# A change to a kernel

A Trainium2 kernel in Tile. Each change is traced through the code before it is run; then its result is given, and at the end why.

## The inputs

From the reference program:

~~~python
D_MODEL = 1024
BATCH = 1
SEQ = 1024
DEPTH = 1
D_FF = 2816
SSM_WIDTH = 512
SSM_GROUP = 16
SSM_GROUPS = SSM_WIDTH // SSM_GROUP
SSM_STATE = 64
DT_MIN = 1e-3
DT_MAX = 1e-1
ATT_HEADS = 8
ATT_HEAD_DIM = 64
ATT_WIDTH = ATT_HEADS * ATT_HEAD_DIM
GRID_W = 64
WIN_H = 8
WIN_W = 16
IN_COLS = SSM_WIDTH + 3 * ATT_WIDTH + 2 * D_MODEL
SPLITS = (SSM_WIDTH,
          SSM_WIDTH + ATT_WIDTH,
          SSM_WIDTH + 2 * ATT_WIDTH,
          SSM_WIDTH + 3 * ATT_WIDTH,
          SSM_WIDTH + 3 * ATT_WIDTH + D_MODEL)
EPS = 1e-6
NEG_INF = -1e30
kernel_name = "hybrid_s5_natten_macaron_encoder"
~~~

The reference program's inputs, by name, type and shape:

~~~text
x: float32 [1, 1024, 1024]
ffn1_norm: float32 [1, 1024]
ffn1_w_gate: float32 [1, 1024, 2816]
ffn1_w_up: float32 [1, 1024, 2816]
ffn1_w_down: float32 [1, 2816, 1024]
mix_norm: float32 [1, 1024]
w_in: float32 [1, 1024, 4096]
ssm_a_re_fwd: float32 [1, 32, 64]
ssm_a_im_fwd: float32 [1, 32, 64]
ssm_log_dt_fwd: float32 [1, 32]
ssm_b_re_fwd: float32 [1, 32, 64, 16]
ssm_b_im_fwd: float32 [1, 32, 64, 16]
ssm_c_re_fwd: float32 [1, 32, 16, 64]
ssm_c_im_fwd: float32 [1, 32, 16, 64]
ssm_a_re_bwd: float32 [1, 32, 64]
ssm_a_im_bwd: float32 [1, 32, 64]
ssm_log_dt_bwd: float32 [1, 32]
ssm_b_re_bwd: float32 [1, 32, 64, 16]
ssm_b_im_bwd: float32 [1, 32, 64, 16]
ssm_c_re_bwd: float32 [1, 32, 16, 64]
ssm_c_im_bwd: float32 [1, 32, 16, 64]
ssm_d: float32 [1, 512]
ssm_w_glu: float32 [1, 512, 512]
ssm_b_glu: float32 [1, 512]
att_rpb: float32 [1, 8, 15, 31]
w_branch_ssm: float32 [1, 512, 1024]
w_branch_att: float32 [1, 512, 1024]
w_out: float32 [1, 1024, 1024]
ffn2_norm: float32 [1, 1024]
ffn2_w_gate: float32 [1, 1024, 2816]
ffn2_w_up: float32 [1, 1024, 2816]
ffn2_w_down: float32 [1, 2816, 1024]
final_norm: float32 [1024]
~~~

## The kernel

This version passes the check below. Parts that the changes do not touch are left out, as marked.

~~~python
import itertools
import math
import concourse.bass as bass
import concourse.tile as tile
from concourse import mybir
F32 = mybir.dt.float32
F32R = mybir.dt.float32r
I32 = mybir.dt.int32
AF = mybir.ActivationFunctionType
ALU = mybir.AluOpType
PSUM = bass.MemoryType.PSUM
DRAM = bass.MemoryType.DRAM
P = 128
KD = 8
NT = 1024
HALF = 512
NF = 22
EPS = 1e-6
BIG = 1e30
G1, GM, G2, GF, DS, BG = 0, 8, 16, 24, 32, 36
NVEC = 40
WHOLE = slice(0, HALF)
# ... lines 23 to 29 stand in the diff
def hs(half):
    return slice(half * HALF, half * HALF + HALF)
RAWS, PARTS = 4, 8
FILLED, ACT, TAIL = 7, 26, 3
NP = NF // 2
FIRST = (1, 2, 6, 7, 5, 4, 3)
THEN = (1, 6, 2, 7, 5, 4, 3)
class Weights:
    def __init__(self, nc, pool):
        self.nc, self.pool = nc, pool
        self.raws, self.loaded, self.live = [], 0, 0
        self.units, self.split, self.at = [], 0, 0
        self.tiles, self.parts, self.pairs, self.jobs = {}, {}, {}, {}
        self.steps = []
    def plan(self, src):
        self.units.append(("u", len(self.raws)))
        self.raws.append(src)
    def plan_half(self, src):
        self.units.append(("h", len(self.raws)))
        self.raws.append(src)
    def plan_pairs(self, pairs, order, later=None):
        for p, q in order:
            if p not in self.pairs:
                self.pairs[p] = {"raw": len(self.raws)}
                self.raws.extend(pairs[p])
# ... lines 55 to 67 left out
    def load(self, upto):
        while self.loaded < min(upto, len(self.raws)) and self.live < RAWS:
            src = self.raws[self.loaded]
            n = src.shape[1]
            raw = self.pool.tile([P, 1024], F32, tag="wr", name="wr", bufs=RAWS)
            self.nc.sync.dma_start(out=raw[:, :n], in_=src)
            self.tiles[self.loaded] = raw
# ... lines 75 to 79 left out
    def blocks(self, p):
        st = self.pairs[p]
        if "S" in st:
            return
        i = st["raw"]
# ... lines 85 to 87 left out
        s3, s2, s4 = (self.spool.tile([P, HALF], F32, tag="ws4", name="ws", bufs=6) for _ in range(3))
# ... lines 89 to 92 left out
    def step(self, n=1):
        for _ in range(min(n, len(self.steps))):
            self.steps.pop(0)()
    def prepare_one(self):
        nc, u = self.nc, self.units[self.split]
        if u[0] == "u":
            i = u[1]
            self.load(i + 1)
            raw = self.tiles[i]
            n = self.raws[i].shape[1]
            hi, lo = (self.pool.tile([P, 1024], F32R, tag="wp", name="wp", bufs=PARTS) for _ in (0, 1))
            cuts = [0, P, n] if self.split < 2 else [0, n]
            for a, b in zip(cuts, cuts[1:]):
                nc.scalar.copy(hi[:, a:b], raw[:, a:b])
                nc.vector.tensor_tensor(
                    out=lo[:, a:b], in0=raw[:, a:b], in1=hi[:, a:b].bitcast(F32), op=ALU.subtract
# ... lines 109 to 111 left out
        else:
            if u[0] == "h":
                i = u[1]
                self.load(i + 1)
                src = self.tiles[i][:, :HALF]
            else:
# ... lines 118 to 120 left out
                src = st["S"][q]
# ... lines 122 to 125 left out
            nc.scalar.copy(hi, src)
            nc.vector.tensor_tensor(out=lo, in0=src, in1=hi.bitcast(F32), op=ALU.subtract)
# ... lines 128 to 130 left out
            else:
                for i, left in st["left"].items():
                    if q in left:
                        left.remove(q)
                        if not left:
                            self.drop(st["raw"] + i)
        if self.split in self.jobs:
            self.job(*self.jobs.pop(self.split))
        self.split += 1
        self.load(len(self.raws))
        if u[0] == "p":
            for v in self.units[self.split : self.split + 4]:
                if v[0] == "p" and self.loaded >= self.pairs[v[1]]["raw"] + 2:
# ... lines 144 to 146 left out
    def prepare(self, upto):
        while self.split < min(upto, len(self.units)):
            self.prepare_one()
# ... lines 150 to 155 left out
    def next(self, ahead=2):
        if ahead is not None:
            self.prepare(self.at + 1 + ahead)
        got = self.parts.pop(self.at)
        self.at += 1
        return got
class Body:
# ... lines 163 to 171 left out
    def square_add(self, st, h, eng=None, sl=WHOLE):
# ... lines 173 to 189 left out
    def rstd(self, st, half, then=None, n=HALF, keep=True, at=0):
# ... lines 191 to 194 left out
        new = lambda x: self.const.tile([P, 8], F32, tag=x, name=x, bufs=2)
# ... lines 196 to 216 left out
        lo = pool.tile([P, HALF], F32R, tag=tag, name="ul", bufs=n)
# ... lines 218 to 236 left out
    def normed(self, h, gcol, u, place):
# ... lines 238 to 241 left out
        def done(d, half):
# ... lines 243 to 250 left out
    def passes(self, banks, w, cols, xh, xl, ks, halves=(0, 1), first=True, last=True):
        wh, wl = w
        n = len(ks)
        for part, xs in ((wh, (xh, xl)), (wl, (xh,))):
            for i, k in enumerate(ks):
                for j, x in enumerate(xs):
                    for half in halves:
                        st = first and part is wh and i == 0 and j == 0
                        sp = last and part is wl and i == n - 1
                        self.mm(banks[half], part[:, cols(i)], x[k][half], st, sp)
                        yield
    def run(self, gen):
        for _ in gen:
            pass
    def plan_ffn(self, W, name, wg, wu, wd, plain):
# ... lines 266 to 279 left out
        src = {
# ... lines 281 to 371 left out
    def work(self, n=1):
        for _ in range(min(n, len(self.todo))):
            self.todo.pop(0)()
    def gate_up_plain(self, f, uh, ul, after):
        W = self.W
        col = lambda i: slice(i * P, i * P + P)
        wg, wu = W.next(1), W.next(1)
        got = []
        for half in (0, 1):
            g, u = {half: self.bank()}, {half: self.bank()}
            for k in range(KD):
                for banks, w in ((g, wg), (u, wu)):
                    self.run(self.passes(banks, w, lambda i: col(k), uh, ul, [k], (half,), k == 0, k == KD - 1))
# ... lines 385 to 398 left out
    def gate_up(self, plain, after):
        nc, W = self.nc, self.W
        fs = range(plain, NF)
        order = [(f, q) for q in FIRST for f in fs[:2]] + [(f, q) for f in fs[2:] for q in THEN]
        st = {f: {} for f in fs}
        bank_of = {1: "a", 2: "a", 6: "b", 7: "b", 4: "b", 5: "c", 3: "c"}
        add = lambda o, u, v: nc.vector.tensor_tensor(out=o, in0=u, in1=v, op=ALU.add)
        new = lambda n: self.tmp.tile([P, HALF], F32, tag="act", name=n, bufs=ACT)
        for n, (f, q) in enumerate(order):
            s = st[f]
            wh, wl = W.next(None)
# ... lines 410 to 422 left out
            if q == 1:
                s["t"] = new("t")
                nc.scalar.copy(s["t"], ps)
            elif q == 6:
                s["u"] = new("u")
                add(s["u"], s["t"], ps)
            elif q == 7:
                s["v"] = new("v")
# ... lines 431 to 447 left out
    def feed(self, steps, plain, others={}):
        rest = {2: ("T3",), 4: ("t1",), 5: ("T1", "t4"), 7: ("T4",), 9: ("B22",)}
        last = 7 * (NF - plain) - 1
        def after(n):
            self.poke()
            for x in rest.get(n, ()):
# ... lines 454 to 463 left out
    def down_load(self, n):
        raw, parts = self.early
        if n < 7 * NP and n not in raw and n not in parts:
            raw[n] = self.tmp.tile([P, HALF], F32, tag="act", name="ar", bufs=ACT)
            self.nc.sync.dma_start(out=raw[n], in_=self.tq[THEN[n // NP] - 1, n % NP])
    def down_split(self, n):
        raw, parts = self.early
        if n < 7 * NP and n not in parts:
# ... lines 472 to 478 stand in the diff
        def load():
            if loads:
                k, half = loads.pop(0)
                nc.sync.dma_start(out=h[k][half], in_=src[k][:, hs(half)])
        blocks = {
            1: (((0, 1), (1, 0), (1, 1)), False), 6: (((0, 1),), False), 2: (((0, 0),), True),
            7: (((1, 1),), False), 5: (((1, 1),), True), 4: (((1, 0),), True),
        }
        banks, todo = {}, self.todo
# ... lines 488 to 494 left out
        def add(i, row, half, bank, ends, sl=WHOLE):
            t, c = h[4 * row + i][half][:, sl], (0.5, -0.5)[row]
            nc.vector.scalar_tensor_tensor(out=t, in0=bank[:, sl], scalar=c, in1=t, op0=ALU.mult, op1=ALU.add)
            if ends:
                done(4 * row + i, half, sl)
        work = self.work
        at = 0
        for q in THEN:
            first = q in (1, 6, 5)
            key = {1: 0, 2: 0, 6: 1, 7: 1, 4: 1, 5: 0, 3: 0}[q]
            if first:
                banks[key] = [self.bank() for _ in range(4)]
            mine = banks[key]
            for p in range(NP - TAIL * (q == 3)):
                for n in range(at + 1, at + 5):
                    self.down_load(n)
                w = W.next(3)
                x = parts.pop(at)
                for i in range(4):
                    product(w, x, i, mine[i], WHOLE, first and p == 0, p == NP - 1, not first)
                for n in (at + 1, at + 2):
                    self.down_split(n)
# ... lines 517 to 522 stand in the diff
                into, ends = blocks[q]
                for row, half in into:
                    for i in range(4):
                        todo.append(lambda i=i, row=row, half=half, mine=mine, ends=ends: add(i, row, half, mine[i], ends))
        last = range(at, at + TAIL)
        units = [W.next(1 if n == at + TAIL - 1 else 2) for n in last]
# ... lines 529 to 533 left out
        for j, sl in enumerate(spans):
            for i in range(4):
                for n in last:
                    product(units[n - at], parts[n], i, mine[i], sl, False, n == last[-1], True)
                while ended:
                    add(*ended.pop(0))
                ended.append((i, 0, 1, mine[i], True, sl))
                work()
                self.poke()
# ... lines 543 to 557 stand in the diff
            return out
        def ts(x, s1, op0, s2=None, op1=None, out=None):
            out = new() if out is None else out
            if op1 is None:
                nc.vector.tensor_scalar(out=out, in0=x, scalar1=s1, scalar2=None, op0=op0)
            else:
                nc.vector.tensor_scalar(out=out, in0=x, scalar1=s1, scalar2=s2, op0=op0, op1=op1)
            return out
        def stt(x, s, y, op0, op1, out=None):
            out = new() if out is None else out
            nc.vector.scalar_tensor_tensor(out=out, in0=x, scalar=s, in1=y, op0=op0, op1=op1)
            return out
        MAGIC = 12582912.0
        def nearest(x, scale):
            n = ts(x, scale, ALU.mult, MAGIC, ALU.add)
            return ts(n, MAGIC, ALU.subtract, out=n)
# ... lines 574 to 694 stand in the diff
        bc = pool.tile([P, 8, 64], F32, name="bc", bufs=1)
        nc.sync.dma_start(out=bc, in_=self.a["ssm_bc"][:, gs, :])
# ... lines 697 to 703 stand in the diff
        br, bi, cr, ci = (blocks(bc[:, :, 16 * i : 16 * i + 16]) for i in range(4))
        nc.gpsimd.memset(pad, 0.0)
        for o, x, y, op in ((bs[:, :, 1], br, bi, ALU.subtract), (bs[:, :, 2], bi, br, ALU.add)):
            m(o, x, fr, ALU.mult)
            m(t, y, fi, ALU.mult)
            m(o, o, t, op)
        for o, x, sign in ((bs[:, :, 0], bs[:, :, 2], -1.0), (cs[:, :, 0], cr, 1.0), (cs[:, :, 1], ci, -1.0), (cs[:, :, 2], cr, -1.0)):
            nc.scalar.activation(out=o, in_=x, func=AF.Copy, scale=sign)
        for d in (0, 1):
# ... lines 713 to 719 stand in the diff
        yield
# ... lines 721 to 733 stand in the diff
        bs, cs, pad = self.quads[b // 4]
# ... lines 735 to 747 stand in the diff
            m(f(t), power(1), row(y), ALU.mult)
            flat = lambda v: v.rearrange("p c g s k -> p (c g s k)")
            m(flat(o), flat(o), flat(t), ALU.add)
    def ssm_table(self, b):
        nc, pool, st = self.nc, self.ssm, self.ss[b]
        m = lambda o, x, y, op: nc.vector.tensor_tensor(out=o, in0=x, in1=y, op=op)
        if b % 4 == 0:
# ... lines 755 to 757 left out
            gs = slice(2 * b, 2 * b + 8)
            for i in range(7):
                n = 1 << i
                sh = [P, 2, 8, n]
                old, new = tab[:, :, :, 0:n], tab[:, :, :, n : 2 * n]
                y = pool.tile([P, 2, 8, 64], F32, tag="ty", name="ty", bufs=1)[:, :, :, 0:n]
                m(new, old, self.cosines[:, i, gs].unsqueeze(1).unsqueeze(3).to_broadcast(sh), ALU.mult)
                m(y, old[:, ::-1], self.sines[:, i, :, gs].unsqueeze(3).to_broadcast(sh), ALU.mult)
                m(new, new, y, ALU.add)
        st["tab"] = (self.tab, slice(2 * (b % 4), 2 * (b % 4) + 2))
    def ssm_operands(self, b):
        nc, pool, st = self.nc, self.ssm, self.ss[b]
        ps = self.bank()
        for c in (0, 1):
            for g in (0, 1):
                o = (2 * c + g) * P
                nc.tensor.transpose(ps[:, o : o + P], st["le"][:, c, g].rearrange("p s c -> p (s c)"), self.ident)
        let = pool.tile([P, 2, 2, P], F32, tag="let", name="let", bufs=2)
        nc.scalar.copy(let.rearrange("p a b c -> p (a b c)"), ps)
# ... lines 777 to 787 left out
        o = pool.tile([32, 2, P], F32, tag="ko", name="ko", bufs=1)
        nc.scalar.copy(o.rearrange("p g c -> p (g c)"), ps)
        rows = self.rows[2 * b : 2 * b + 2].rearrange("g c n -> c g n")
        nc.scalar.dma_start(out=rows[:, :, P:RL], in_=o[0:16, :, 0:112])
        nc.scalar.dma_start(out=rows[:, :, 0:112], in_=o[16:32, :, 16:P])
    def ssm_loads(self, b):
# ... lines 794 to 805 stand in the diff
        for c in (0, 1):
            for g in (0, 1):
                self.mm(ps[:, c, g], st["let"][:, c, g], st["u"][:, g])
        e = pool.tile([P, 2, 2, P], F32, tag="ev", name="ev", bufs=1)
        nc.scalar.copy(e[0:64], ps[0:64])
        nc.scalar.copy(e[64:128].rearrange("p c g j -> p (c g) j"), ps[64:128].rearrange("p c g j -> p (c g) j")[:, :, ::-1])
        st["e"] = e
    def rotate(self, x, st):
        nc, pool = self.nc, self.ssm
        tab, gs = st["tab"]
        c = tab[:, 0, gs, :].rearrange("p g j -> p (g j)")
        s = tab[:, 1, gs, :].rearrange("p g j -> p (g j)")
# ... lines 818 to 820 left out
        nc.vector.tensor_tensor(out=ta, in0=xx, in1=c.unsqueeze(1).to_broadcast([P, 2, 2 * P]), op=ALU.mult)
        nc.vector.tensor_tensor(out=tb, in0=xx, in1=s.unsqueeze(1).to_broadcast([P, 2, 2 * P]), op=ALU.mult)
        return ta, tb
    def ssm_scan(self, b):
        nc, pool, st = self.nc, self.ssm, self.ss[b]
        ta, tb = self.rotate(st["e"], st)
        yield
# ... lines 828 to 830 left out
        nc.vector.tensor_tensor(out=f(w[:, 1]), in0=ta[:, 1], in1=tb[:, 0], op=ALU.subtract)
        for c in (0, 1):
            for g in (0, 1):
                r = self.rho[:, 2 * b + g : 2 * b + g + 1].to_broadcast([P, P])
# ... lines 835 to 838 left out
        yield
# ... lines 840 to 842 left out
        for c, op in ((0, ALU.subtract), (1, ALU.add)):
# ... lines 844 to 846 left out
        nc.scalar.copy(s2[0:64, :, 1:P], x2[0:64, :, 0 : P - 1])
        nc.scalar.copy(s2[64:128, :, P - 2 :: -1], x2[64:128, :, 0 : P - 1])
        st["s"] = s
    def ssm_leave(self, b):
        nc, pool, st = self.nc, self.ssm, self.ss.pop(b)
# ... lines 852 to 857 left out
        y = pool.tile([P, 2, P], F32, tag="sy", name="sy", bufs=1)
        nc.scalar.copy(y.rearrange("p g j -> p (g j)"), ps)
# ... lines 860 to 862 left out
    def ssm_steps(self):
        self.sx = self.ssm.tile([P, 2, 2, P], F32, name="sx", bufs=1)
        self.nc.vector.memset(self.sx, 0.0)
        self.quads = {}
        quad = [self.ssm_quad(q) for q in range(4)]
        next(quad[0])
        for n in range(NB + 5):
            if 0 <= n - 3 < NB:
                self.ssm_loads(n - 3)
            if 0 <= n - 4 < NB:
                self.ssm_enter(n - 4)
            yield
            scan = self.ssm_scan(n - 4) if 0 <= n - 4 < NB else iter(())
            next(scan, None)
            yield
            if 0 <= n - 5 < NB:
                self.ssm_leave(n - 5)
            yield
            next(scan, None)
            yield
            next(scan, None)
            if 0 <= n - 2 < NB:
                self.ssm_operands(n - 2)
            if n == 1:
                next(quad[0])
            if n % 2 and n // 4 < 3:
                next(quad[n // 4 + 1])
            yield
            if 0 <= n - 3 < NB:
                self.ssm_table(n - 3)
            if n == 0 or (n % 4 == 2 and n // 4 < 3):
                next(quad[(n + 2) // 4])
            yield
            if n < NB:
                self.ssm_wide(n)
            yield
    def plan_mix(self, W):
# ... lines 900 to 906 left out
        for hp in range(4):
            W.plan(a["w_in"][4 + hp])
            W.plan(a["w_in"][8 + hp])
        for i in range(4):
            W.plan(a["w_glu"][i])
        for i in range(8):
# ... lines 913 to 925 stand in the diff
                nc.vector.tensor_tensor(
                    out=zv[:, 4 * half : 4 * half + 4], in0=src[:, :, ::-1], in1=rs[:, :, ::-1], op=ALU.mult
                )
            for b in range(4):
                for g in (0, 1):
                    o = 32 * b + 16 * g
                    nc.sync.dma_start(
                        out=self.zs[4 * c + b].rearrange("(s c) g j -> g c s j", s=8)[g],
                        in_=z[o : o + 16].rearrange("p (s j) -> p s j", s=8),
                    )
        for c in range(4):
            w = W.next()
            banks = {}
# ... lines 939 to 945 stand in the diff
                while self.later:
# ... lines 947 to 955 stand in the diff
            w = W.next()
# ... lines 957 to 965 stand in the diff
            banks = [self.bank() for _ in range(4)]
            for q in range(4):
                wh, wl = W.next()
                for part, xs in ((wh, u), (wl, u[:1])):
                    for i in (0, 1):
                        k = 2 * q + i
                        for j, x in enumerate(xs):
                            for t in range(4):
                                self.mm(
                                    banks[t], x[k][half][:, t * P : t * P + P], part[:, i * HALF : i * HALF + HALF],
                                    k == 0 and j == 0 and part is wh, k == KD - 1 and part is wl,
                                )
                                yield
            for t in range(4):
                v = self.big.tile([P, HALF], F32, tag="b", name="V")
                nc.scalar.activation(out=v, in_=banks[t], func=AF.Copy, scale=self.rt[half][:, 2 * t : 2 * t + 1])
                V.append(v)
    def heads(self, u):
        nc, W = self.nc, self.W
        box = {}
        def queries_keys(hp, own, stage):
            got = []
            for which in (0, 1):
                w = W.next()
                banks = [self.bank(), self.bank()]
                if hp == 3 and which:
                    for k in range(KD):
                        yield from self.passes(
                            banks, w, lambda i: slice(k * P, k * P + P), *u, [k], (0, 1), k == 0, k == KD - 1
                        )
                else:
                    yield from self.passes(banks, w, lambda i: slice(i * P, i * P + P), *u, range(KD))
                place = (self.big, "b", None) if own else (self.mix, "qk", 8)
                new = lambda: place[0].tile([P, HALF], F32R, tag=place[1], name="qk", bufs=place[2])
                hi, lo = ([new(), new()] for _ in (0, 1))
                scale = 1.0 if which else -0.125
                for half in (0, 1):
                    t = stage.tile([P, HALF], F32, tag="st", name="qt", bufs=4)
                    nc.vector.tensor_tensor(out=t, in0=banks[half], in1=self.rs[half], op=ALU.mult)
                    nc.scalar.activation(out=hi[half], in_=t, func=AF.Copy, scale=scale)
                    nc.vector.scalar_tensor_tensor(
                        out=lo[half], in0=t, scalar=scale, in1=hi[half].bitcast(F32), op0=ALU.mult, op1=ALU.subtract
# ... lines 1008 to 1011 left out
    def attend(self, V, queries_keys, box, y, s, at):
        nc, pool = self.nc, self.mix
        bm = self.bm
        def fill(n):
            for _ in range(n):
                if next(filler, "end") == "end" and not jobs and not loaded:
                    next(ahead, None)
        def window(c):
            return max(c - 1, 0), min(c + 1, 7)
        def scores(hp, c):
# ... lines 1022 to 1025 left out
            for half in (0, 1):
                a, b = max(lo, 4 * half), min(hi, 4 * half + 3)
                kk = slice((a - 4 * half) * P, (b - 4 * half + 1) * P)
                for i, (x, y) in enumerate(((qh, kh), (ql, kh), (qh, kl)) if a <= b else ()):
# ... lines 1030 to 1055 left out
        def turn(c, s):
# ... lines 1057 to 1062 left out
            nc.scalar.copy(pt[:, : n * P], ps[:, : n * P])
            return pt
        out = {}
        def values(hp, c, pt):
            lo, hi = window(c)
            half = c // 4
            if c % 4 == 0:
                out["ps"] = self.bank()
            ps = out["ps"]
            for i in range(lo, hi + 1):
                for e in (0, 1):
                    o = ps[64 * e : 64 * e + 64, (c % 4) * P : (c % 4) * P + P]
                    d = slice((2 * hp + e) * 64, (2 * hp + e) * 64 + 64)
                    self.mm(o, V[i][:, d], pt[e][:, (i - lo) * P : (i - lo + 1) * P], i == lo, i == hi)
            if c % 4 == 3 and hp < 3:
                t = pool.tile([P, HALF], F32, tag="yh", name="yh", bufs=2)
                nc.vector.tensor_copy(t, ps)
                nc.sync.dma_start(out=self.ya[hp, :, hs(half)], in_=t)
            elif c % 4 == 3:
                hi, lo = (self.big.tile([P, HALF], F32R, tag="b", name="at") for _ in (0, 1))
                self.split(hi, lo, ps)
                at[0][3][half], at[1][3][half] = hi, lo
# ... lines 1085 to 1088 left out
        end = len(items)
# ... lines 1090 to 1123 left out
    def bias(self, h):
        nc, pool = self.nc, self.pre
        raw = pool.tile([P, 384], F32, tag="raw", name="raw", bufs=1)
        src = self.a["rpb"][h]
# ... lines 1128 to 1141 left out
    def gelu(self):
        nc = self.nc
        view = lambda x: x.rearrange("p (t r c) -> p c t r", t=4, r=16)
# ... lines 1145 to 1174 left out
    def glu(self, y, held):
        nc, W = self.nc, self.W
        for d in range(4):
            w = W.next()
            banks = [self.bank(), self.bank()]
# ... lines 1180 to 1186 left out
        for d, half, _ in held:
# ... lines 1188 to 1203 left out
        for i, (d, half, g) in enumerate(held):
# ... lines 1205 to 1211 left out
        t = pool.tile([P, HALF], F32, tag="st", name="ft", bufs=4)
# ... lines 1213 to 1215 left out
        (out, _, i, half, scale), t = got
        nc = self.nc
        hi, lo = (self.big.tile([P, HALF], F32R, tag="b", name="fp") for _ in (0, 1))
# ... lines 1219 to 1223 left out
    def merge_ahead(self, a):
        W = self.W
        ahead, ba = self.ahead = [W.next(), W.next(1)], {}
        for d in (0, 1):
            banks = [self.bank(), self.bank()]
            col = lambda i: slice((4 + i) * P, (5 + i) * P)
# ... lines 1230 to 1232 left out
    def merge(self, s, a):
        nc, W = self.nc, self.W
# ... lines 1235 to 1253 left out
        def product(x, w, o, half, ks=range(4), ps=None):
            banks = {half: ps or self.bank()}
            col = lambda i: slice((o + ks[i]) * P, (o + ks[i]) * P + P)
# ... lines 1257 to 1260 left out
        for _ in range(5):
            load()
        for _ in range(4):
# ... lines 1264 to 1293 left out
    def project(self, m, h, done):
        nc, W = self.nc, self.W
        for half in (0, 1):
            for d in range(KD):
                w = W.next()
                ps = {half: self.bank()}
                self.run(self.passes(ps, w, lambda i: slice(i * P, i * P + P), *m, range(KD), (half,)))
                self.poke()
                nc.vector.tensor_tensor(out=h[d][half], in0=h[d][half], in1=ps[half], op=ALU.add)
                done(d, half)
    def build(self):
        nc, tc, a = self.nc, self.tc, self.a
        pool = lambda name, bufs=1, **kw: tc.tile_pool(name=name, bufs=bufs, **kw)
        with pool("const") as const, pool("w", 3) as wp, pool("big", 48) as big, pool("dram", space=DRAM) as dram, pool(
            "psum", 8, space=PSUM
        ) as psum, tc.manual_schedule():
            self.const, self.big, self.psum = const, big, psum
            self.later, self.todo, self.rs, self.rt = [], [], {}, {}
            self.W = W = Weights(nc, wp)
            scratch = lambda name, shape: dram.tile(shape, F32, name=name)
            self.zs = scratch("zs", [NB, P, 2, P])
            self.ys = scratch("ys", [4 * P, NT])
            self.rows = scratch("rows", [NG, 16, RL])
            self.k0s = scratch("k0s", [4, P, P])
            self.gs = scratch("gs", [16, P, NT])
            self.ya = scratch("ya", [4, P, NT])
            self.sd = scratch("sd", [4, P, NT])
            self.hd = scratch("hd", [KD, P, NT])
            self.tq = scratch("tq", [7, NP, P, HALF])
            self.sums = {i: scratch(f"sums{i}", [4, NP, P, HALF]) for i in (1, 2)}
            self.hm = scratch("hm", [KD, P, NT])
# ... lines 1325 to 1327 left out
            h = [self.pair(F32, "h") for _ in range(KD)]
            self.vecs = const.tile([P, NVEC], F32, name="vecs")
            nc.sync.dma_start(out=self.vecs, in_=a["vecs"])
            for k in range(KD):
                nc.sync.dma_start(out=h[k][0], in_=a["x"][k][:, hs(0)])
                if k < 2:
                    W.load(k + 1)
            for k in range(KD):
                nc.sync.dma_start(out=h[k][1], in_=a["x"][k][:, hs(1)])
# ... lines 1337 to 1339 left out
            nc.vector.memset(self.ones, 1.0 / NT)
            self.eps = const.tile([P, 1], F32, name="eps")
            nc.vector.memset(self.eps, EPS)
            um = self.new_u()
            with pool("ffn1", 2) as self.tmp:
# ... lines 1345 to 1355 left out
                for k in range(KD):
                    self.enter(h, k, 0, G1, u, big, "b")
                    if k < 2:
                        W.prepare(k + 1)
                    square(k, 0)
                add_up(0)
                for k in range(KD):
                    self.enter(h, k, 1, G1, u, big, "b")
                for k in range(KD):
                    square(k, 1)
                W.prepare(4)
# ... lines 1367 to 1369 left out
                def after1(n):
# ... lines 1371 to 1374 left out
                    if n == KD:
                        W.prepare(6)
                        self.evac_plain(*held.pop(0))
                        self.evac_plain(*held.pop(0))
                def after2(n):
                    if n == 4:
                        self.evac_plain(*held.pop(0))
                        self.evac_plain(*held.pop(0))
# ... lines 1383 to 1399 left out
                more = {6: "B11", 8: "ahead", 12: "B21"}
                held += self.gate_up_plain(2, *u, after2)
                W.fill(FILLED)
                steps["T2"]()
                self.feed(steps, 3, {0: lambda: self.evac_plain(*held.pop(0)), 3: lambda: self.evac_plain(*held.pop(0))})
                h2 = [self.pair(F32, "h") for _ in range(KD)]
                mix_done = self.normed(h2, GM, um, ((big, "b"), (big, "b")))
# ... lines 1407 to 1427 stand in the diff
                self.mask = self.pre.tile([P, 2, 384], F32, name="mask")
                nc.sync.dma_start(out=self.mask, in_=a["mask"])
                with pool("glu") as self.tmp:
                    queries_keys, box = self.heads(um)
                    g = self.gelu()
                    next(g)
                    self.bias(0)
                    self.bias(1)
                    rest = itertools.chain(rest, queries_keys(0, True, self.tmp))
                    for n, _ in enumerate(rest):
                        if n > GELU[0] and n % GELU[1] == 0:
                            next(g, None)
                    self.run(g)
                with pool("mix") as self.mix:
                    self.attend(V, queries_keys, box, yp, s, at)
            with pool("ffn2", 2) as self.tmp:
                W.spool = self.tmp
                m = self.merge(s, at)
                x = [self.pair(F32, "h2") for _ in range(KD)]
                for half in (0, 1):
                    for k in range(KD):
                        nc.sync.dma_start(out=x[k][half], in_=self.hd[k][:, hs(half)])
                sums = [{}, {}]
                steps = self.combine(x, G2)
                def entered(d, half):
                    self.square_add(sums[half], x[d][half], nc.vector)
                    nc.sync.dma_start(out=self.hm[d][:, hs(half)], in_=x[d][half])
# ... lines 1455 to 1468 left out
                h = [self.pair(F32, "h3") for _ in range(KD)]
                spans = [(0, WHOLE), (1, slice(0, 256)), (1, slice(256, HALF))]
                sts, ended = [{}, {}], [0, 0, 0]
                last = len(spans) - 1
                def finish(at, rs):
                    half, sl = spans[at]
                    n = sl.stop - sl.start
                    def leave(k):
                        t = h[k][half][:, sl]
                        if at == last:
# ... lines 1479 to 1485 left out
                        eng = nc.scalar if at == last and k % 2 else nc.sync
                        eng.dma_start(out=self.out[k][:, o + sl.start : o + sl.stop], in_=t)
                    for k in range(KD):
                        if at:
# ... lines 1490 to 1492 left out
                def done2(d, half, sl):
                    t = h[d][half][:, sl]
                    at = spans.index((half, sl)) if (half, sl) in spans else None
                    self.square_add(sts[half], t, nc.vector, sl)
                    for i in range(len(spans)) if at is None else (at,):
                        if spans[i][0] == half:
                            ended[i] += 1
                            if i < last:
                                tt = h[d][half][:, spans[i][1]]
                                nc.scalar.activation(out=tt, in_=tt, func=AF.Copy, scale=self.vecs[:, GF + d : GF + d + 1])
                    if at is not None and ended[at] == KD:
                        then = lambda rs: finish(at, rs)
                        self.defer(
                            2, lambda: self.rstd(sts[half], half, then, sl.stop - sl.start, at < last, sl.start)
                        )
                self.feed_down(h, self.hm, done2, [sl for _, sl in spans[1:]])
                while self.later:
                    self.poke()
def layout(inputs):
# ... lines 1512 to 1519 left out
    a["x"] = c(x.reshape(KD, P, NT))
# ... lines 1521 to 1530 left out
    col = lambda v: v.reshape(-1, P).T
    a["vecs"] = c(
        np.concatenate(
            [col(f[n]) for n in ("ffn1_norm", "mix_norm", "ffn2_norm", "final_norm", "ssm_d", "ssm_b_glu")], axis=1
# ... lines 1535 to 1540 left out
    cs = [
# ... lines 1542 to 1545 left out
    flat = np.zeros((8, 520), r.dtype)
# ... lines 1547 to 1574 left out
~~~

## The check

Each version is built for the chip and then run in the instruction-level simulator with its race detector on. The run must end, and the outputs must be finite and agree with the reference within bounds. A version can fail by a data race, a semaphore race, a deadlock, NaN or inf, wrong values, a read of memory that it has not written, or a refusal by the build. The simulator fills memory that was never written with NaN and refuses most reads of bytes that still belong to an earlier tile. Tile gives a tile its slot at its first write; tiles of one tag take their slots in the order in which the code first writes them, while other ready work may be reordered; a deadlock over slots is found when the kernel is built.

## Change 1, to the kernel above

~~~diff
--- before.py
+++ after.py
@@ -23,7 +23,7 @@
 NG = 32
 NB = 16
 RL = 240
-PACE, LEAD = 6, (40, 110)
+PACE, LEAD = 7, 48
 GELU = (12, 8)
 FILL = (36, 6, 6)
 FETCH, RATE, GLU, LATE = 16, (0, 4, 4, 2), 23, 29
@@ -472,7 +472,7 @@
             hi, lo = (self.tmp.tile([P, HALF], F32R, tag="act", name="ap", bufs=ACT) for _ in (0, 1))
             self.split(hi, lo, raw.pop(n))
             parts[n] = (hi, lo)
-    def feed_down(self, h, src, done, spans):
+    def feed_down(self, h, src, done, spans, side=iter(())):
         nc, W = self.nc, self.W
         parts = self.early[1]
         loads = [(k, half) for ks, half in ((range(4), 1), (range(4, KD), 0), (range(4, KD), 1), (range(4), 0)) for k in ks]
@@ -517,6 +517,7 @@
                 load()
                 work(2 if q == 6 or p < 2 else 1)
                 self.poke()
+                next(side, None)
                 at += 1
             if q != 3:
                 work(NF)
@@ -543,15 +544,23 @@
         while ended:
             add(*ended.pop(0))
         work(NF)
-    def ssm_params(self, pool, keep):
+    def ssm_params(self):
         nc = self.nc
-        raw = pool.tile([P, 3, NG], F32, name="sraw")
+        tile = lambda name: self.big.tile([P, HALF], F32, tag="b", name=name)
+        view = lambda t, o, *n: t[:, o : o + math.prod(n)].rearrange(
+            "p (a b) -> p a b" if len(n) == 2 else "p (a b c) -> p a b c", **dict(zip("abc", n))
+        )
+        scratch, scratch4, kept, sines = (tile(n) for n in ("sp", "sc", "kept", "sines"))
+        powers = [tile("lpow"), tile("lpow")]
+        L = [view(t, 0, 9, NG) for t in powers]
+        raw = view(powers[0], 9 * NG, 3, NG)
         nc.sync.dma_start(out=raw, in_=self.a["ssm_p"])
         are, aim, ldt = raw[:, 0, :], raw[:, 1, :], raw[:, 2, :]
         count = [0]
         def new():
+            o = count[0] % 16 * NG
             count[0] += 1
-            return pool.tile([P, NG], F32, tag="sp", name=f"sp{count[0]}", bufs=14)
+            return scratch[:, o : o + NG]
         def tt(x, y, op, out=None):
             out = new() if out is None else out
             nc.vector.tensor_tensor(out=out, in0=x, in1=y, op=op)
@@ -574,121 +583,137 @@
         def exp(x):
             x = ts(x, -104.0, ALU.max, 89.0, ALU.min)
             n = nearest(x, 1.44269504088896341)
+            yield
             r = stt(n, -0.693359375, x, ALU.mult, ALU.add)
             stt(n, 2.12194440e-4, r, ALU.mult, ALU.add, out=r)
             t = ts(r, 1.9875691500e-4, ALU.mult)
             for c in (1.3981999507e-3, 8.3334519073e-3, 4.1665795894e-2, 1.6666665459e-1):
                 stt(t, c, r, ALU.add, ALU.mult, out=t)
+                yield
             z = tt(r, r, ALU.mult)
             stt(t, 5.0000001201e-1, z, ALU.add, ALU.mult, out=t)
             tt(t, r, ALU.add, out=t)
             ts(t, 1.0, ALU.add, 2.0, ALU.mult, out=t)
             ts(n, 126.0, ALU.add, 0.0, ALU.max, out=n)
-            e = pool.tile([P, NG], I32, tag="se", name="se", bufs=1)
-            nc.vector.tensor_scalar(out=e, in0=n, scalar1=8388608.0, scalar2=None, op0=ALU.mult)
-            return tt(t, e.bitcast(F32), ALU.mult, out=t)
+            yield
+            e = new()
+            nc.vector.tensor_scalar(out=e.bitcast(I32), in0=n, scalar1=8388608.0, scalar2=None, op0=ALU.mult)
+            return tt(t, e, ALU.mult, out=t)
         def sincos(x):
             n = nearest(x, 2.0 / math.pi)
+            yield
             r = stt(n, -1.5703125, x, ALU.mult, ALU.add)
             stt(n, -4.837512969970703125e-4, r, ALU.mult, ALU.add, out=r)
             stt(n, -7.54978995489188216e-8, r, ALU.mult, ALU.add, out=r)
+            yield
             ts(r, -0.8, ALU.max, 0.8, ALU.min, out=r)
             q = nearest(n, 0.25)
             stt(q, -4.0, n, ALU.mult, ALU.add, out=q)
+            yield
             z = tt(r, r, ALU.mult)
             s = ts(z, -1.9515295891e-4, ALU.mult, 8.3321608736e-3, ALU.add)
             tt(s, z, ALU.mult, out=s)
+            yield
             stt(s, -1.6666654611e-1, z, ALU.add, ALU.mult, out=s)
             tt(s, r, ALU.mult, out=s)
             tt(s, r, ALU.add, out=s)
+            yield
             c = ts(z, 2.443315711809948e-5, ALU.mult, -1.388731625493765e-3, ALU.add)
             tt(c, z, ALU.mult, out=c)
+            yield
             stt(c, 4.166664568298827e-2, z, ALU.add, ALU.mult, out=c)
             tt(c, z, ALU.mult, out=c)
             stt(z, -0.5, c, ALU.mult, ALU.add, out=c)
             ts(c, 1.0, ALU.add, out=c)
+            yield
             ea = ts(q, 0.0, ALU.is_equal)
             eb = ts(q, 1.0, ALU.is_equal)
             ec = ts(q, -1.0, ALU.is_equal)
+            yield
             tt(eb, ec, ALU.subtract, out=eb)
             tt(q, q, ALU.mult, out=q)
             ts(q, 4.0, ALU.is_equal, out=q)
             tt(ea, q, ALU.subtract, out=ea)
+            yield
             sn = tt(s, ea, ALU.mult)
             t = tt(c, eb, ALU.mult)
             tt(sn, t, ALU.add, out=sn)
+            yield
             tt(c, ea, ALU.mult, out=c)
             tt(s, eb, ALU.mult, out=s)
             tt(c, s, ALU.subtract, out=c)
             return sn, c
-        dt = exp(ldt)
+        dt = yield from exp(ldt)
         zr, zi = tt(are, dt, ALU.mult), tt(aim, dt, ALU.mult)
-        mag = exp(zr)
+        mag = yield from exp(zr)
         yield
-        sn, cs = sincos(zi)
+        sn, cs = yield from sincos(zi)
         yield
-        L = pool.tile([P, 2, 9, NG], F32, name="lpow")
         def cmul(o, x, y, n):
-            t = pool.tile([P, 4, NG], F32, tag="sc", name="sc", bufs=2)
-            u = pool.tile([P, 4, NG], F32, tag="sc", name="sc", bufs=2)
-            t, u = t[:, :n], u[:, :n]
+            t, u = (view(scratch4, o, 4, NG)[:, :n] for o in (0, 4 * NG))
             tt(x[0], y[0], ALU.mult, out=t)
             tt(x[1], y[1], ALU.mult, out=u)
             tt(t, u, ALU.subtract, out=o[0])
+            yield
             tt(x[0], y[1], ALU.mult, out=t)
             tt(x[1], y[0], ALU.mult, out=u)
             tt(t, u, ALU.add, out=o[1])
         def lam(k, n=1):
-            return (L[:, 0, k : k + n, :], L[:, 1, k : k + n, :])
+            return (L[0][:, k : k + n, :], L[1][:, k : k + n, :])
         def wide(k, n):
             return tuple(x.to_broadcast([P, n, NG]) for x in lam(k))
-        nc.vector.memset(L[:, 0, 0, :], 1.0)
-        nc.vector.memset(L[:, 1, 0, :], 0.0)
-        tt(mag, cs, ALU.mult, out=L[:, 0, 1, :])
-        tt(mag, sn, ALU.mult, out=L[:, 1, 1, :])
-        cmul(lam(2), lam(1), lam(1), 1)
-        cmul(lam(3, 2), lam(1, 2), wide(2, 2), 2)
-        cmul(lam(5, 4), lam(1, 4), wide(4, 4), 4)
-        self.PW, self.PO = (keep.tile([P, 2, NB, 2, 2, 8], F32, name=n) for n in ("pw", "po"))
+        nc.vector.memset(L[0][:, 0, :], 1.0)
+        nc.vector.memset(L[1][:, 0, :], 0.0)
+        tt(mag, cs, ALU.mult, out=L[0][:, 1, :])
+        tt(mag, sn, ALU.mult, out=L[1][:, 1, :])
+        yield from cmul(lam(2), lam(1), lam(1), 1)
+        yield from cmul(lam(3, 2), lam(1, 2), wide(2, 2), 2)
+        yield from cmul(lam(5, 4), lam(1, 4), wide(4, 4), 4)
+        self.PW, self.PO = (
+            [tile(n).rearrange("p (b c g s) -> p b c g s", b=NB, c=2, g=2) for _ in (0, 1)] for n in ("pw", "po")
+        )
         for c in (0, 1):
             for i in (0, 1):
-                for copy, o, x, y in (
-                    (nc.scalar.copy, self.PW, L[0:64, c, 0:8, :], L[64:128, c, 7::-1, :]),
-                    (nc.gpsimd.tensor_copy, self.PO, L[0:64, c, 1:9, :], L[64:128, c, 8:0:-1, :]),
+                for o, x, y in (
+                    (self.PW[c], L[c][0:64, 0:8, :], L[c][64:128, 7::-1, :]),
+                    (self.PO[c], L[c][0:64, 1:9, :], L[c][64:128, 8:0:-1, :]),
                 ):
                     for half, z in ((slice(0, 64), x), (slice(64, 128), y)):
-                        copy(o[half, c, :, i], z.rearrange("p s (b g) -> p b g s", g=2))
-        yield
+                        nc.scalar.copy(o[half, :, i], z.rearrange("p s (b g) -> p b g s", g=2))
+                        yield
         den = tt(are, are, ALU.mult)
         t = tt(aim, aim, ALU.mult)
         tt(den, t, ALU.add, out=den)
         nc.vector.reciprocal(t, den)
-        nr, ni = ts(L[:, 0, 1, :], 1.0, ALU.subtract), L[:, 1, 1, :]
-        self.f = keep.tile([P, 2, NG], F32, name="sf")
+        nr, ni = ts(L[0][:, 1, :], 1.0, ALU.subtract), L[1][:, 1, :]
+        self.f = view(kept, 0, 2, NG)
         u, v = tt(nr, are, ALU.mult), tt(ni, aim, ALU.mult)
+        yield
         tt(u, v, ALU.add, out=u)
         tt(u, t, ALU.mult, out=self.f[:, 0, :])
+        yield
         tt(ni, are, ALU.mult, out=u)
         tt(nr, aim, ALU.mult, out=v)
         tt(u, v, ALU.subtract, out=u)
         tt(u, t, ALU.mult, out=self.f[:, 1, :])
         yield
-        self.rho = keep.tile([P, NG], F32, name="rho")
+        self.rho = kept[:, 2 * NG : 3 * NG]
         tt(mag, mag, ALU.mult, out=mag)
         tt(mag, mag, ALU.mult, out=mag)
         tt(mag, mag, ALU.mult, out=self.rho)
-        self.cosines = keep.tile([P, 7, NG], F32, name="cosines")
-        self.sines = keep.tile([P, 7, 2, NG], F32, name="sines")
+        self.cosines = view(kept, 3 * NG, 7, NG)
+        self.sines = view(sines, 0, 7, 2, NG)
         for i in range(9):
             t, u = tt(cs, cs, ALU.mult), tt(sn, sn, ALU.mult)
             v = tt(cs, sn, ALU.mult)
+            yield
             if i > 1:
                 cs, sn = self.cosines[:, i - 2], self.sines[:, i - 2, 1]
             tt(t, u, ALU.subtract, out=cs)
             ts(v, 2.0, ALU.mult, out=sn)
             if i > 1:
                 nc.scalar.activation(out=self.sines[:, i - 2, 0], in_=sn, func=AF.Copy, scale=-1.0)
-        yield
+            yield
     def ssm_quad(self, q):
         nc, pool = self.nc, self.ssm
         gs = slice(8 * q, 8 * q + 8)
@@ -697,7 +722,7 @@
         yield
         bs, cs = (pool.tile([P, 4, 3, 2, 16], F32, tag=n, name=n, bufs=2) for n in ("bs", "cs"))
         pad = pool.tile([P, 4, 2, 2, 2, 16], F32, name="pad", bufs=2)
-        t = pool.tile([P, 4, 2, 16], F32, name="bt", bufs=1)
+        t = pool.tile([P, 4, 2, 16], F32, tag="bt", name="bt", bufs=1)
         m = lambda o, x, y, op: nc.vector.tensor_tensor(out=o, in0=x, in1=y, op=op)
         blocks = lambda x: x.rearrange("p (b g) k -> p b g k", g=2)
         fr, fi = (blocks(self.f[:, c, gs].unsqueeze(2).to_broadcast([P, 8, 16])) for c in (0, 1))
@@ -713,7 +738,7 @@
             s = slice(64 * d, 64 * d + 64)
             for c in (0, 1):
                 nc.scalar.copy(pad[s, :, c, :, d, :], bs[s, :, 1 + c])
-        flat = pool.tile([P, 2, 4, 32], F32, name="flat", bufs=1)
+        flat = pool.tile([P, 2, 4, 32], F32, tag="sy", name="flat", bufs=1)
         for c in (0, 1):
             nc.scalar.copy(flat[:, c], bs[:, :, 1 + c].rearrange("p b g k -> p b (g k)"))
         self.quads[q] = (bs, cs, pad)
@@ -721,13 +746,13 @@
         ps = self.bank()[:, :P]
         for c in (0, 1):
             self.mm(ps, flat[:, c].rearrange("p b k -> p (b k)"), cs[:, :, c], c == 0, c == 1)
-        o = pool.tile([P, P], F32, name="k0o", bufs=1)
+        o = pool.tile([P, P], F32, tag="bt", name="k0o", bufs=1)
         nc.vector.scalar_tensor_tensor(
             out=o, in0=self.ident, scalar=self.vecs[:, DS + q : DS + q + 1], in1=ps, op0=ALU.mult, op1=ALU.add
         )
-        nc.sync.dma_start(out=self.k0s[q], in_=o)
+        nc.gpsimd.dma_start(out=self.k0s[q], in_=o)
         src = bass.AP(tensor=self.k0s.tensor, offset=self.k0s.offset + q * P * P, ap=[[16 * P + 16, 8], [P, 16], [1, 16]])
-        nc.sync.dma_start(out=self.rows[gs, :, 112:128], in_=src)
+        nc.gpsimd.dma_start(out=self.rows[gs, :, 112:128], in_=src)
         yield
     def ssm_wide(self, b):
         pool, st = self.ssm, self.ss.setdefault(b, {})
@@ -735,13 +760,13 @@
         bb, bi, cc, ci = bs[:, b % 4, 1:3], bs[:, b % 4, 0:2], cs[:, b % 4, 0:2], cs[:, b % 4, 1:3]
         st["pad"] = pad[:, b % 4]
         sh = [P, 4, 8, 16]
-        place = lambda n: self.big.tile([P, HALF], F32, tag="b", name=n).rearrange("p (c g s k) -> p c g s k", c=2, g=2, s=8)
-        st["le"] = place("le")
-        st["lo"] = place("lo")
+        place = lambda n, m: pool.tile([P, 2, 2, 8, 16], F32, tag=n, name=n, bufs=m)
+        st["le"] = place("le", 2)
+        st["lo"] = place("lo", 6)
         for o, w, x, y in ((st["le"], self.PW, bb, bi), (st["lo"], self.PO, cc, ci)):
             t = pool.tile([P, 2, 2, 8, 16], F32, tag="ta", name="lt", bufs=1)
             f = lambda v: v.rearrange("p c g s k -> p (c g) s k")
-            power = lambda c: w[:, c, b].rearrange("p c g s -> p (c g) s").unsqueeze(3).to_broadcast(sh)
+            power = lambda c: w[c][:, b].rearrange("p c g s -> p (c g) s").unsqueeze(3).to_broadcast(sh)
             row = lambda v: v.rearrange("p c g k -> p (c g) k").unsqueeze(2).to_broadcast(sh)
             m = lambda o, x, y, op: self.nc.vector.tensor_tensor(out=o, in0=x, in1=y, op=op)
             m(f(o), power(0), row(x), ALU.mult)
@@ -794,12 +819,12 @@
         nc, pool, st = self.nc, self.ssm, self.ss[b]
         st["m"] = pool.tile([P, 2, P], F32, tag="mm", name="sm", bufs=3)
         st["u"] = pool.tile([P, 2, P], F32, tag="su", name="su", bufs=3)
-        nc.sync.dma_start(out=st["u"], in_=self.zs[b])
+        nc.gpsimd.dma_start(out=st["u"], in_=self.zs[b])
         for g in (0, 1):
             src = bass.AP(
                 tensor=self.rows.tensor, offset=self.rows.offset + (2 * b + g) * 16 * RL, ap=[[16, 8], [RL, 16], [1, P]]
             )
-            nc.sync.dma_start(out=st["m"][:, g], in_=src)
+            nc.gpsimd.dma_start(out=st["m"][:, g], in_=src)
     def ssm_enter(self, b):
         nc, pool, st = self.nc, self.ssm, self.ss[b]
         ps = self.bank().rearrange("p (c g j) -> p c g j", c=2, g=2)
@@ -913,13 +938,13 @@
             W.plan(a["w_br"][i])
         for i in range(16):
             W.plan(a["w_out"][i % 8])
-    def ssm_inputs(self, u, pool, side):
+    def ssm_inputs(self, u):
         nc, W = self.nc, self.W
         col = lambda i: slice(i * P, i * P + P)
         view = lambda x: x.rearrange("p (c s r) -> p c s r", c=4, s=8)
         waiting = []
         def leave(c, banks):
-            z = pool.tile([P, NT], F32, tag="z", name="z", bufs=2)
+            z = self.ssm.tile([P, NT], F32, tag="z", name="z", bufs=1)
             zv = z.rearrange("p (s r c) -> p c s r", s=8, r=16)
             for half in (0, 1):
                 src, rs = view(banks[half]), view(self.rs[half])
@@ -939,7 +964,7 @@
             for halves in ((0,), (1,)) if c == 0 else ((0, 1),):
                 banks.update({half: self.bank() for half in halves})
                 ks = [*range(4, KD), *range(4)]
-                self.run(self.passes(banks, w, lambda i: col(ks[i]), *u, ks, halves))
+                yield from self.passes(banks, w, lambda i: col(ks[i]), *u, ks, halves)
                 self.poke()
             waiting.append((c, banks))
             if c:
@@ -947,9 +972,6 @@
                     self.poke()
                 while waiting:
                     leave(*waiting.pop(0))
-            else:
-                W.prepare(W.at + 3)
-            side()
     def gates(self, u):
         nc, W = self.nc, self.W
         for c in range(16):
@@ -957,9 +979,9 @@
             banks = [self.bank(), self.bank()]
             yield from self.passes(banks, w, lambda i: slice(i * P, i * P + P), *u, range(KD))
             for half in (0, 1):
-                g = self.ssm.tile([P, HALF], F32, tag="g", name="g", bufs=2)
+                g = self.big.tile([P, HALF], F32, tag="b", name="g")
                 nc.scalar.copy(g, banks[half])
-                nc.sync.dma_start(out=self.gs[c, :, hs(half)], in_=g)
+                nc.scalar.dma_start(out=self.gs[c, :, hs(half)], in_=g)
     def values(self, u, V):
         nc, W = self.nc, self.W
         for half in (0, 1):
@@ -1407,21 +1429,19 @@
                 def done1(d, half, sl):
                     mix_done(d, half)
                     nc.sync.dma_start(out=self.hd[d][:, hs(half)], in_=h2[d][half])
-                self.feed_down(h2, a["x"], done1, [WHOLE])
-            with pool("keep") as keep:
-                with pool("sp") as sp:
-                    g = self.ssm_params(sp, keep)
-                    self.ssm_inputs(um, sp, lambda: (next(g, None), next(g, None), next(g, None)))
-                    self.run(g)
-                with pool("ssm") as self.ssm:
-                    self.ss = {}
-                    g = self.ssm_steps()
-                    V = []
-                    rest = itertools.chain(self.gates(um), self.values(um, V))
-                    for n, _ in enumerate(rest):
-                        if n % PACE == 0 and not LEAD[0] < n < LEAD[1] and next(g, "end") == "end":
-                            break
-                    self.run(g)
+                g = self.ssm_params()
+                self.feed_down(h2, a["x"], done1, [WHOLE], g)
+                self.run(g)
+            with pool("ssm") as self.ssm:
+                self.ss = {}
+                g = self.ssm_steps()
+                V = []
+                rest = itertools.chain(self.ssm_inputs(um), self.gates(um), self.values(um, V))
+                for n, _ in enumerate(rest):
+                    if n >= LEAD and n % PACE == 0 and next(g, "end") == "end":
+                        break
+                self.run(g)
+                self.PW = self.PO = self.cosines = self.sines = self.rho = self.f = None
             yp, s, at = (([[None, None] for _ in range(4)], [[None, None] for _ in range(4)]) for _ in (0, 1, 2))
             with pool("pre") as self.pre:
                 self.bm = {}
~~~

### Trace

1. The diff, hunk by hunk.
 - `PACE, LEAD` become 7 and 48.
 - `feed_down` gains `side`, advanced once per product trip.
 - `ssm_params` drops its pools. It takes ten [P, 512] fp32 tiles of tag "b" and cuts views out of them. `new()` now hands out 32-column slices of one tile, `scratch`.
 - `exp`, `sincos` and `cmul` become generators. `L` is split in two, and PW and PO become two tiles each.
 - `ssm_quad`: "bt" and "sy" tags are shared, and two DMAs move to gpsimd.
 - `ssm_wide`: "le" (2) and "lo" (6) move into the ssm pool.
 - `ssm_loads`: DMAs move to gpsimd.
 - `ssm_inputs` becomes a generator, with z in the ssm pool, one buffer.
 - `gates`: g goes to "b", with its DMA on scalar.
 - `build`: the parameters run inside feed_down, and the ssm pool opens afterwards.

2. Views. `raw` sits at columns 288 to 383 of `powers[0]`, while L[0] takes 0 to 287, so they are disjoint. `kept` holds f at 0 to 63, rho at 64 to 95 and cosines at 96 to 319. `sines` needs 7·2·32 = 448 of 512. `scratch4` holds two pieces of 128. PW and PO need 16·2·2·8 = 512 each. All fit.

3. The scratch slices. The new code is `o = count[0] % 16 * NG`, so allocation k gets slice k mod 16, whatever is still in use. Formerly each value was its own tile in tag "sp" with 14 buffers, and a slot came back only when its tile was done. Does any value outlive 16 allocations? Ordering between overlapping slices keeps accesses in program order, but it does not preserve a value that the program itself overwrites.

4. The count, by hand, over calls whose `out` is None plus `e = new()`.
 - `exp(ldt)`: x 0, n 1, r 2, t 3, z 4, e 5. dt is slice 3.
 - `zr, zi`: 6, 7.
 - `exp(zr)`: x 8, n 9, r 10, t 11, z 12, e 13. mag is slice 11.
 - `sincos(zi)`: n 14, r 15, q 16 (slice 0), z 17 (1), s 18 (2), c 19 (3), ea 20 (4), eb 21 (5), ec 22 (6), sn 23 (7), t 24 (8).

 dt is dead when c takes slice 3, and zi is read for the last time in the first `r = stt(...)`, before sn takes slice 7. On return, cs is slice 3, sn slice 7 and mag slice 11.

5. After that. `cmul` always passes `out`, so it counts nothing. `den` is 25 (slice 9), and `t` is 26 (10). `nr` from `ts(L[0][:, 1, :], 1.0, ALU.subtract)` is 27, which is slice 11. That is mag. mag's next read is `tt(mag, mag, ALU.mult, out=mag)` for rho, later in program order. So rho becomes (Re λ − 1)^8 instead of |λ|^8. That is the first overwritten live value.

6. The rest of the count: u 28 (12), v 29 (13). In the doubling loop, trip i=0 takes t 30 (14), u 31 (15), v 32 (0). It writes cos 2θ to slice 3 and sin 2θ to slice 7 correctly. Trip i=1 takes t 33 (1), u 34 (2), v 35 (3). Slice 3 is cs. `v = tt(cs, sn, ALU.mult)` replaces cs in place. Then `tt(t, u, ALU.subtract, out=cs)` writes c = cos 4θ over v, and `ts(v, 2.0, ALU.mult, out=sn)` reads that, giving sn = 2c instead of sin 4θ.

7. Consequence for trips i=2 to i=8. The pair (c, 2c) has modulus √5·|c|, and each trip squares the complex number. After trip 2 the modulus is 5c², after trip 7 (5c²)^32, after trip 8 (5c²)^64. For c near 1 the values run (−3, 4), (−7, −24), then modulus 5^4, 5^8, 5^16, and 5^32 ≈ 2.3e22 after trip 7. Trip 8 squares components of about 1e22, past the fp32 limit of 3.4e38, so t and u reach inf and `t - u` can be inf − inf. Any element with 5c² above about 4, |cos 4θ| above 0.89, gets there. Among 128·32 values of θ, such elements are practically assured.

8. Is trip 8 used? Its results land in `self.cosines[:, 6]` and `self.sines[:, 6]`. `ssm_table` multiplies by `self.cosines[:, i, gs]` for i up to 6 to fill columns 64 to 127, and `rotate` multiplies e by that table. So inf or NaN enters the scan operands and then the mixer output. rho above 1, where Re λ − 1 is below −1, pushes the 128-step scan the same way.

9. Could anything stop the kernel earlier? Slots of "b": um appears to take 32 (eight k, two halves, hi and lo), plus ten here is 42 of 48. In the ssm stage, 32 + 6 kept (kept, sines, PW, PO) + 8 of V leaves 2 for g. Other residents are in lines left out. The ssm pool adds le and lo (16 KiB) and z (4 KiB) while keep goes away; the full total cannot be formed from the printed lines.

10. Order of zs. `ssm_inputs` yields 48 times per c, 192 in all. The generator g starts at n=49; trip 3, after 21 yields, calls `ssm_loads(0)` at about n=196, after the last `leave`. The DMAs moved to gpsimd are plain copies, legal there; Tile orders them on the DRAM tiles.

11. Legality. `out=e.bitcast(I32)` is a 4-byte SBUF slice written by VectorE, then read as F32 bits, as before. The `raw` DMA is the first write of `powers[0]`. Every slice is written before its first read, so no unwritten memory is met.

12. Weighing. Steps 5 and 6 are certain on every schedule, since the aliasing is in program order. Both make wrong numbers; step 7 shows that the second one overflows through repeated squaring before any output is compared. A build refusal over space remains possible but has no printed evidence. The forecast is inf or NaN arising in the rotation tables.

Verdict before the run: it produces NaN or inf (chance of passing: 3 in 100).

### Result

The version produced NaN or inf.

~~~text
NonfiniteError: sp_3636 has 4096 nonfinite elements, 100%
~~~

## Trying a fix

Step 6 found this fault: v of the second trip lands on cs. sp_3636 is likely scratch, and 4096 is 128·32, one slice. Step 7's growth overflows in the squares, before step 8's tables. Step 5's mag has the same fault; a longer cycle mends both.

~~~diff
--- before.py
+++ after.py
@@ -559,7 +559,8 @@
         count = [0]
         def new():
-            o = count[0] % 16 * NG
+            slot = count[0] % 24
             count[0] += 1
-            return scratch[:, o : o + NG]
+            home, o = (scratch, slot * NG) if slot < 16 else (scratch4, (slot - 8) * NG)
+            return home[:, o : o + NG]
         def tt(x, y, op, out=None):
             out = new() if out is None else out
~~~

The longest live spans are mag, allocation 11 until 29 is taken, and cs, 19 until 38; both are under 24. The eight added slices fill columns 256 to 511 of scratch4, clear of cmul's 0 to 255, so no tile is added. scratch4 is first written sooner, in sincos, which could disturb slot order. The larger risk is a race or wrong value in the moved DMAs or the ssm stage, which the overflow hid. Passing is more likely than not. Chance of passing: 80 in 100.

The patched version passed the check.

The run confirms that a cycle of 24 slices removes the overflow and gives right values; the patched version was not run on a chip. The patch cures the fault. It adds no tile and gives up no part of the change, though `scratch4` is in use from `sincos` on. The feared trouble in the moved DMAs and the ssm stage did not show. No run separates the `mag` overwrite from the `cs` one, and no further place shows the same slip.

## Why change 1 failed

The rule comes from the code: a rotating slice must not return while its value is still to be read. Before the change, each value was a tile of its own and its slot stayed taken until the last access. With slices of one tile, dependencies only keep the overwriting write in its place in program order. A chip would compute the same wrong numbers, since the overwrites are in program order.

The trace in hindsight. The forecast was right. Step 6 decided it, with step 7's repeated squaring; both recount correctly. Step 12 is off only in its last sentence, which has the inf or NaN arise in the rotation tables: the message places it in the `sp` scratch, before step 8's tables are used. The message gives 4096 nonfinite elements, 100%, while step 7 has the overflow only where 5c² is above about 4; the printed lines do not give the values of θ, so they do not account for the whole slice. Step 5's overwrite of `mag` is real but is not what the message reports; the patched version has neither overwrite. Step 9 rested on left-out lines and a guess about `um`; the build refusal that step 12 left open did not occur, in the failing version or in the patched version.

To carry over. When separately managed scratch tiles become slices handed out by a counter modulo a size, number every allocation and check that each value's last read comes no later than the instruction that next writes its slice, including values carried through a loop.
